# A change to a kernel

A Trainium2 kernel in raw Bass. Each change is traced through the code before it is run; then its result is given, and at the end why.

## The inputs

From the reference program:

~~~python
D_MODEL = 2048
BATCH = 1
SEQ = 256
DEPTH = 1
DEC_BATCH = 1
DEC_SEQ = 64
PAST_LEN = 256
CHUNK = 64
Q_BLOCK = 128
ATT_HEADS = 8
ATT_HD = 64
ATT_WIDTH = ATT_HEADS * 2 * ATT_HD
ROPE_DIM = ATT_HD // 4
ROPE_THETA = 500000.0
SSM_WIDTH = D_MODEL - ATT_WIDTH
SSM_P = 16
SSM_GROUPS = SSM_WIDTH // SSM_P
SSM_N = 64
DT_MIN = 0.001
DT_MAX = 0.1
IN_WIDTH = 3 * ATT_WIDTH + SSM_WIDTH
PEER_HEADS = 8
PEER_KEYS = 128
PEER_EXPERTS = PEER_KEYS * PEER_KEYS
PEER_QDIM = 256
PEER_HALF = PEER_QDIM // 2
PEER_TOPK = 16
PEER_BLOCK = 128
EPS = 1e-6
NEG_INF = -1e30
kernel_name = 'hymba_diffattn_s5_peer_stream_step'
~~~

The reference program's inputs, by name, type and shape:

~~~text
x_prompt: float32 [1, 256, 2048]
x_sample: float32 [1, 64, 2048]
cache_k: float32 [1, 1, 256, 8, 2, 64]
cache_v: float32 [1, 1, 256, 8, 128]
state_ssm_re: float32 [1, 1, 64, 64]
state_ssm_im: float32 [1, 1, 64, 64]
norm1_g: float32 [1, 2048]
w_in: float32 [1, 2048, 4096]
q_norm_g: float32 [1, 64]
k_norm_g: float32 [1, 64]
lambda_q1: float32 [1, 64]
lambda_k1: float32 [1, 64]
lambda_q2: float32 [1, 64]
lambda_k2: float32 [1, 64]
subln_g: float32 [1, 128]
ssm_a_re: float32 [1, 64, 64]
ssm_a_im: float32 [1, 64, 64]
ssm_log_dt: float32 [1, 64]
ssm_b_re: float32 [1, 64, 64, 16]
ssm_b_im: float32 [1, 64, 64, 16]
ssm_c_re: float32 [1, 64, 16, 64]
ssm_c_im: float32 [1, 64, 16, 64]
ssm_d: float32 [1, 1024]
w_glu: float32 [1, 1024, 1024]
b_glu: float32 [1, 1024]
w_out: float32 [1, 2048, 2048]
norm2_g: float32 [1, 2048]
w_peer_q: float32 [1, 2048, 2048]
peer_keys: float32 [1, 8, 2, 128, 128]
peer_u: float32 [1, 16384, 2048]
peer_v: float32 [1, 16384, 2048]
~~~

## The kernel

This version passes the check below. Parts that the changes do not touch are left out, as marked.

~~~python
import math
import numpy as np
import concourse.bass as bass
from concourse import mybir
from contextlib import ExitStack
F32 = mybir.dt.float32
F32R = mybir.dt.float32r
BF16 = mybir.dt.bfloat16
U32 = mybir.dt.uint32
I32 = mybir.dt.int32
ALU = mybir.AluOpType
ACT = mybir.ActivationFunctionType
AX = mybir.AxisListType
P = 128
D = 2048
T_PROMPT, T_SAMPLE = 256, 64
T = T_PROMPT + T_SAMPLE
TILES = [(0, 128), (128, 128), (256, 64)]
NT = len(TILES)
DC = D // P
COLS = 512
BLOCK = 2048
HEADS, HD = 8, 64
PAST = 256
SSM_P, GROUPS, SSM_N = 16, 64, 64
GP = GROUPS // 2
STEP = 8
CH_PROMPT, CH_SAMPLE = T_PROMPT // STEP, T_SAMPLE // STEP
CH = CH_PROMPT + CH_SAMPLE
SEG = CH_SAMPLE
SEGS = CH // SEG
PH, PK, TOPK = 8, 128, 16
HC = 2 * PH
EPS = 1e-6
LAM_INIT = 0.8 - 0.6 * math.exp(-0.3 * 0)
SLOTS = 4
SECS = [48, 48, 32]
SECTIONS = len(SECS)
SEC_AT = [sum(SECS[:s]) for s in range(SECTIONS)]
GI = 8
GCH = PK // GI
GT = 16
GTB = T // GT
LOW = -3.0e38
TWO_PI = (6.28125, 0.0019350051879882812, 3.0199159819e-07)
N_IN, N_GLU, N_OUT, N_PQ = 32, 4, 16, 16
B_IN, B_GLU = 0, N_IN
B_OUT = B_GLU + N_GLU
B_PQ = B_OUT + N_OUT
B_EXP = B_PQ + N_PQ
GATE_EXP = 23
GATE_FIRST, GATE_LAST = 25, 45
def gate_batches(block):
    blocks, total = GATE_LAST - GATE_FIRST + 1, T // 4
    return [m for m in range(total) if GATE_FIRST + m * blocks // total == block]
def build(nc, io):
    ctx = ExitStack()
    def sb(name, shape, dt=F32):
        return ctx.enter_context(nc.sbuf_tensor(name, shape, dt))
    def sem(name):
        return ctx.enter_context(nc.semaphore(name))
    with ctx:
        ARENA = 43590
# ... lines 64 to 66 left out
        with ExitStack() as front:
            arena = front.enter_context(nc.sbuf_tensor("arena", [P, ARENA], F32))
            small = front.enter_context(nc.sbuf_tensor("small", [P, 960], F32))
        with ExitStack() as front:
            xT = front.enter_context(nc.sbuf_tensor("xT", [P, DC, T], F32))[:, :, :]
        with ExitStack() as front:
            front.enter_context(nc.sbuf_tensor("arena_before_xn2T", [P, 12288], F32))
            xn2T = front.enter_context(nc.sbuf_tensor("xn2T", [P, DC, T], F32))[:, :, :]
# ... lines 75 to 78 left out
        psum = ctx.enter_context(nc.psum_tensor("psum", [P, 8, COLS], F32))
        used = [0]
        def stat(*dims):
            n = math.prod(dims)
            used[0] += n
            assert used[0] <= 960, used
            r = small[:, used[0] - n:used[0]]
            return r.rearrange("p (a b) -> p a b", a=dims[0]) if len(dims) == 2 else r
        def at(word, *dims):
            n = math.prod(dims)
            assert word + n <= ARENA, (word, dims)
            r = arena[:, word:word + n]
            if len(dims) == 2:
                return r.rearrange("p (a b) -> p a b", a=dims[0])
            if len(dims) == 3:
                return r.rearrange("p (a b c) -> p a b c", a=dims[0], b=dims[1])
            return r
        def spread(ap, *shape):
            return ap.broadcast_to(list(shape))
# ... lines 98 to 112 left out
        WX = [at(17408, GP, 128), at(21504, GP, 128)]
        tmp_big = at(0, GP, 128)
        bbar = [at(4096, 512), at(4608, 512)]
        PWR, PWI = at(14336, 9, GP), at(14624, 9, GP)
# ... lines 117 to 121 left out
        AJR, AJI = at(28160, 8, GP), at(28416, 8, GP)
        CA = [at(29696, GP, 128), at(25600, GP, 128)]
# ... lines 124 to 136 left out
        X = at(0, STEP * 1024)
        dprod = at(6464, GROUPS, SSM_P)
        Xg = at(14336, 2, 1024)
        UG = at(8192, GROUPS, CH)
        FS = at(14336, CH, 2 * GP)
        WTs = at(5440, 2, 512)
        HP = at(0, SEGS * (SEG + 1), 2 * GP).rearrange("p (s c) x -> p s c x", s=SEGS)
# ... lines 144 to 147 left out
        AR, AN = at(43040, SEG, 2 * GP), at(10752, SEG, 2 * GP)
        Y = at(17408, STEP * 1024)
# ... lines 150 to 156 left out
        sc = at(10240, NT, D)
        sc2 = at(16384, 4, PK)
        cand, cand2 = at(18432, PH, 256), at(16384, PH, 256)
        eq_k = at(18432, PH * TOPK, TOPK)
# ... lines 161 to 169 left out
        def ex(word, n, dt=F32):
            r = experts[:, word:word + n]
            return r if dt == F32 else r.bitcast(dt)
        H = ex(0, max(SECS) * T).rearrange("p (i t) -> p i t", i=max(SECS))
        gstream = [ex(15360 + GI * T * i, GI * T) for i in range(2)]
        acc = ex(20480, DC * T).rearrange("p (a b) -> p a b", a=DC)
        g_stage = [ex(20480 + GT * PK * i, GT * PK) for i in range(2)]
        oneB = [ex(24576 + 1024 * i, 1024).rearrange("p (t j) -> p t j", t=8) for i in range(2)]
        oneA = [ex(26624 + 1024 * i, 1024).rearrange("p (t j) -> p t j", t=8) for i in range(2)]
        gT, iT, jT = (ex(15360 + T * i, T) for i in range(3))
        x3 = ex(0, NT * D).rearrange("p (a b) -> p a b", a=NT)
        def a_block(s):
            return B_EXP + 2 * SEC_AT[s]
        def b_block(s, half):
            return a_block(s) + SECS[s] + half * SECS[s] // 2
        xd = x_parts[:, :, :, :].rearrange("p a d t -> p (a d t)").rearrange("p (d c) -> p d c", d=DC)
        LOW_AT = (384, 512, 320)
        def dense_part(p, j, n):
            t0 = LOW_AT[n] if p else TILES[n][0]
            return xd[:, 4 * j:4 * j + 4, t0:t0 + TILES[n][1]]
        def peer_part(p, j, n):
            t0, r = TILES[n]
            return x_parts[:, p, 4 * j:4 * j + 4, t0:t0 + r]
        fold = at(25600, COLS)
        def bank(b, n=COLS):
            return psum[:, b, 0:n]
        names = """consts x0 x1 x2 ssq var std xn tr1 xT x1_hi x1_lo mask ca dk
            slot0 slot1 slot2 slot3 in_mm in_out in_fold u_saved s5in
            lam_e lam s5dt s5exp s5sin s5w k7mm k7out k7st tz v_out k_out
            hvar hstd qk_ready qk_tr qkT  xg cache s_mm s_sm s_mx s_exp w_ready w_tr wT wT_part pv o_out
            ovar ostd o_ready xs ug_tr ug wt_tr wt f_mm f_out hp hc h_out y_mm y_gl y_save y_in0 y_in1
            yT_tr y_hi y_lo glu_mm glu_b glu_s s_ready mix_tr mix_hi mix_lo x_re out_mm out_x bg
            ssq2 var2 std2 xn2 tr2 xn2T keys x_hi qT sc_mm sc_out gmx gex picks pick_tr
            x_lo w_hi w_lo w_used iota_ps eqa one gs_mm gs_out gw0 gw1 gm0 gm1 h_g e_w g_lo g_hi e_o e_acc x_sv x_bk fin_tr fin y_out dve rec""".split()
        S = {n: sem(n) for n in names}
        class Chain:
            def __init__(self, eng, name):
                self.eng, self.sem, self.n = eng, S[name], 0
            def add(self, ins):
                self.n += 1
                ins.then_inc(self.sem, 1)
            def wait(self):
                self.eng.wait_ge(self.sem, self.n)
            def __call__(self, ins):
                self.add(ins)
                self.wait()
        block = ctx.enter_context(nc.Block())
        CONSTS = [(ident[:, :], io["ident"]), (g1, io["norm1_g"]), (g2, io["norm2_g"]),
                  (iota, io["iota"].partition_broadcast(P)), (rope, io["rope"]), (qk_g[:, 0, :], io["q_g"].partition_broadcast(P)),
                  (qk_g[:, 1, :], io["k_g"].partition_broadcast(P)), (sub_g, io["sub_g"].partition_broadcast(P)),
                  (h0[:, 0:GP], io["h0_re"]), (h0[:, GP:], io["h0_im"]), (dmask, io["dmask"]),
                  (skip, io["skip"])] + [
                      (lam_in[:, i, :], io[n].partition_broadcast(P)) for i, n in enumerate(("lq1", "lq2", "lk1", "lk2"))]
        S5IN = [(prm[:, 0, :], io["a_re"]), (prm[:, 1, :], io["a_im"]), (prm[:, 2, :], io["log_dt"])] + [
            (bcin[:, i, :], io[n]) for i, n in enumerate(("b_re", "b_im", "c_re", "c_im"))]
        ALL_CONSTS = 16 * len(CONSTS)
        @block.sync
        def _(sp):
            for n, (t0, r) in enumerate(TILES):
                sp.dma_start(x_tok[0:r, n, :], io["x"][t0:t0 + r, :]).then_inc(S[f"x{n}"], 16)
            def turn(source, first, base, i, free=True):
                for s in range(SLOTS):
                    src = io[source][bass.ds(i * SLOTS + (first + s), 1)].rearrange("o p n -> (o p) n")
                    if free:
                        sp.wait_ge(S["w_lo"], i * (4 * SLOTS) + 4 * (base + s - SLOTS + 1))
                    sp.dma_start(ring[:, s, :], src).then_inc(S[f"slot{s}"], 16)
            sp.wait_ge(S["x2"], 16)
# ... lines 237 to 284 left out
            for n, (t0, r) in enumerate(TILES):
                sp.dma_start(io["x_tmp"][t0:t0 + r, :], x2[0:r, n, :]).then_inc(S["x_sv"], 16)
            with sp.Fori(1, N_PQ // SLOTS) as i:
                turn("w_pq", 0, B_PQ, i)
            for s in range(SECTIONS):
                with sp.Fori(0, SECS[s] // SLOTS) as i:
                    turn("peer_u", SEC_AT[s], a_block(s), i)
                with sp.Fori(0, SECS[s] // SLOTS) as i:
                    turn("peer_v", SEC_AT[s], b_block(s, 0), i)
            sp.wait_ge(S["g_lo"], 2 * PK)
            sp.wait_ge(S["x_sv"], 16 * NT)
            for n, (t0, r) in enumerate(TILES):
                sp.dma_start(x3[0:r, n, :], io["x_tmp"][t0:t0 + r, :]).then_inc(S["x_bk"], 16)
            for n, (t0, r) in enumerate(TILES):
                sp.wait_ge(S["fin"], 4 * (n + 1))
                sp.dma_start(io["y"][t0:t0 + r, :], x3[0:r, n, :]).then_inc(S["y_out"], 16)
            sp.wait_ge(S["y_out"], 16 * NT)
        @block.gpsimd
        def _(pool):
# ... lines 304 to 306 left out
            def low_parts(first, end):
                with pool.Fori(first // SLOTS, end // SLOTS) as i:
                    for k in range(SLOTS):
                        for q in range(4):
                            pool.wait_ge(S["w_hi"], i * (4 * SLOTS) + (4 * k + q + 1))
                            pool.tensor_tensor(w_parts[:, q, 1, :], ring[:, k, 512 * q:512 * (q + 1)], w_parts[:, q, 0, :].bitcast(F32),
                                               ALU.subtract).then_inc(S["w_lo"], 1)
            low_parts(B_IN, B_IN + N_IN)
            pool.wait_ge(S["in_out"], 8 * NT)
# ... lines 316 to 318 left out
            def cols(ap):
                return ap.rearrange("p g (j n) -> p g j n", j=STEP)
            def steps(ap):
                return spread(ap.rearrange("p j g -> p g j").unsqueeze(3), *four)
            def chans(ap):
                return spread(ap.rearrange("p (g n) -> p g n", g=GP).unsqueeze(2), *four)
            rr, ri, cre, cim, ncim = steps(AJR), steps(AJI), chans(bcin[:, 2, :]), chans(bcin[:, 3, :]), chans(nci)
            pool.tensor_tensor(cols(CA[0]), rr, cre, ALU.mult).then_inc(S["ca"], 1)
# ... lines 327 to 351 left out
        def _(act):
# ... lines 353 to 361 left out
            def high_rows(j, part, ready, hi_s, src=None):
                for n, (t0, r) in enumerate(TILES):
                    m = NT * j + n
                    act.wait_ge(S[ready], m + 1)
                    rows = bank(4 + m % 4).rearrange("p (a b) -> p a b", a=4)[:, :, 0:r] if src is None else src[:, 4 * j:4 * j + 4, t0:t0 + r]
                    act.activation(part(0, j, n), rows, ACT.Copy).then_inc(S[hi_s], 1)
            def start_product(block, *rows):
                high_rows(0, *rows)
                high_rows(1, *rows)
                for b in range(1, 4):
                    high(0, block + b)
                    if b < 3:
                        high_rows(b + 1, *rows)
            def high(i, b, turn=SLOTS):
                k = b % SLOTS
                act.wait_ge(S[f"slot{k}"], i * (16 * turn // SLOTS) + 16 * (b // SLOTS + 1))
                for q in range(4):
                    if not (isinstance(i, int) and i == b == 0):
                        act.wait_ge(S["w_used"], i * (4 * turn) + (4 * b + q - 3))
                    act.activation(w_parts[:, q, 0, :], ring[:, k, 512 * q:512 * (q + 1)], ACT.Copy).then_inc(S["w_hi"], 1)
            high(0, B_IN)
            start_product(B_IN, dense_part, "xT", "x1_hi", xT)
# ... lines 384 to 392 left out
            def evac_in(i, c2):
                for n, (t0, r) in enumerate(TILES):
                    dst = proj[0:r, bass.ds(i, 1), n, c2 * COLS:(c2 + 1) * COLS].rearrange("p o n -> p (o n)")
                    act.wait_ge(S["in_mm"], i * (2 * NT) + (c2 * NT + n + 1))
                    act.activation(dst, psum[0:r, 3 * c2 + n, :] if n < 2 else psum[64:128, 3 * c2 + n, :], ACT.Copy).then_inc(S["in_out"], 1)
            for b in range(4, 8):
                high(0, b)
# ... lines 400 to 420 left out
            for n, (t0, r) in enumerate(TILES):
                for j in range(4):
                    act.wait_ge(S["qk_tr"], 4 * n + j + 1)
                    act.activation(qkT[:, 4 * j:4 * j + 4, t0:t0 + r],
                                   bank((4 * n + j) % 8).rearrange("p (a b) -> p a b", a=4)[:, :, 0:r], ACT.Copy).then_inc(S["qkT"], 1)
            keys_of = [128, 256, 320]
            def products_out(parity):
                act.wait_ge(S["k7mm"], parity + 1)
                act.activation(k7.rearrange("p (g c n) -> p c g n", c=2, n=SSM_P)[:, parity],
                               bank(5).rearrange("p (g n) -> p g n", g=GP), ACT.Copy).then_inc(S["k7out"], 1)
            def weights_T(u):
                n, h = divmod(u, HEADS)
                r, kk = TILES[n][1], keys_of[n]
                act.wait_ge(S["w_tr"], u + 1)
                if u >= 2:
                    act.wait_ge(S["pv"], u - 1)
                full = kk // P
                src = bank(4).rearrange("p (a b) -> p a b", a=4)
                act.activation(wT[:, u % 2, 0:full, 0:r], src[:, 0:full, 0:r], ACT.Copy).then_inc(S["wT"], 1)
                if kk % P:
                    act.activation(wT[0:64, u % 2, full, 0:r], src[0:64, full, 0:r], ACT.Copy).then_inc(S["wT_part"], 1)
            for u in range(NT * HEADS):
                n, h = divmod(u, HEADS)
# ... lines 444 to 455 left out
            for k in range(8):
                act.wait_ge(S["ug_tr"], k + 1)
                act.activation(UG[:, 8 * k:8 * k + 8, :], bank(k, 320).rearrange("p (a b) -> p a b", a=8), ACT.Copy).then_inc(S["ug"], 1)
            for q in range(16):
                act.wait_ge(S["wt_tr"], q + 1)
                if q >= 2:
                    act.wait_ge(S["f_mm"], q - 1)
                act.activation(WTs[:, q % 2, :], bank(6 + q % 2), ACT.Copy).then_inc(S["wt"], 1)
                if q in (2, 5, 8):
                    n, r = q // 3, TILES[q // 3][1]
# ... lines 466 to 499 left out
            def queries_out(c):
                act.wait_ge(S["w_used"], 4 * B_PQ + 16 * (c + 1))
                for k in range(4):
                    act.activation(qT[:, 4 * c + k, :], bank(4 * (c % 2) + k, T), ACT.Copy).then_inc(S["qT"], 1)
            def scores_out(c):
                for n, (t0, r) in enumerate(TILES):
                    act.wait_ge(S["sc_mm"], NT * c + n + 1)
                    act.activation(sc[0:r, n, COLS * c:COLS * (c + 1)], psum[0:r, 4 * (c % 2) + n, :], ACT.Copy).then_inc(S["sc_out"], 1)
            for b in range(4, N_PQ):
                high(0, B_PQ + b)
                if b % 4 == 0:
                    queries_out(b // 4 - 1)
                if b > 4 and b % 4 == 1:
                    scores_out(b // 4 - 1)
            high(0, a_block(0))
            queries_out(3)
            def gelu(s, i, k):
                act.wait_ge(S["w_used"], i * 16 + 4 * (a_block(s) + k + 1))
                act.activation(H[:, bass.ds(i * 4 + k, 1), :].rearrange("p o t -> p (o t)"), bank(k % 2, T),
                               ACT.Gelu_apprx_tanh).then_inc(S["h_g"], 1)
            def gates_out(m):
                tb, part = divmod(m, GT // 4)
                if part == 0 and tb >= 2:
                    act.wait_ge(S[f"gw{tb % 2}"], 16 * (tb // 2))
                act.wait_ge(S["gs_mm"], m + 1)
                stage = g_stage[tb % 2].rearrange("p (i t) -> p i t", t=GT)[:, :, 4 * part:4 * part + 4]
                act.activation(stage, bank(2 + m % 3).rearrange("p (t i) -> p i t", t=4), ACT.Copy).then_inc(S["gs_out"], 1)
                if part == GT // 4 - 1:
                    act.wait_ge(S["gs_out"], m + 1)
                    act.dma_start(io["g_tmp"][:, :, tb, :].rearrange("c p x -> p c x"),
                                  g_stage[tb % 2].rearrange("p (c x) -> p c x", c=GCH)).then_inc(S[f"gw{tb % 2}"], 16)
            def gates_in(c):
                if c >= 2:
                    act.wait_ge(S["e_w"], GI * (c - 1))
                act.dma_start(gstream[c % 2], io["g_tmp"][c].rearrange("p b x -> p (b x)")).then_inc(S[f"gm{c % 2}"], 16)
            act.wait_ge(S["x_sv"], 16 * NT)
            for s in range(SECTIONS):
                a, b0, n = a_block(s), b_block(s, 0), SECS[s]
                if s:
                    act.wait_ge(S["e_w"], SEC_AT[s])
                    act.wait_ge(S["g_lo"], 2 * SEC_AT[s])
                    high(0, a + 1)
                    gelu(s, 0, 0)
                    for k in range(2, SLOTS):
                        high(0, a + k)
                        gelu(s, 0, k - 1)
                    with act.Fori(1, n // SLOTS) as i:
                        for k in range(SLOTS):
                            high(i, a + k)
                            gelu(s, i + (-1 if k == 0 else 0), (k - 1) % SLOTS)
                    high(0, b0)
                    gelu(s, n // SLOTS - 1, SLOTS - 1)
                else:
                    for b in range(n):
                        high(0, a + b + 1)
                        gelu(0, 0, b)
                        if b == 0:
                            scores_out(3)
                        if b == GATE_EXP:
                            for t in range(NT):
                                r = TILES[t][1]
                                act.wait_ge(S["gmx"], t + 1)
                                act.activation(gate[0:r, t, :], gate[0:r, t, :], ACT.Exp).then_inc(S["gex"], 1)
                        for m in gate_batches(b):
                            gates_out(m)
                    act.wait_ge(S["gw0"], 16 * (GTB // 2))
                    act.wait_ge(S["gw1"], 16 * (GTB // 2))
                    gates_in(0)
                    gates_in(1)
                for k in range(n // 2):
                    if k:
                        high(0, b0 + k)
                    c = SEC_AT[s] // GI + k // 4
                    if k % 4 == 1 and 1 <= c < GCH - 1:
                        gates_in(c + 1)
                with act.Fori(n // 8, n // 4) as i:
                    for k in range(SLOTS):
                        high(i, b0 + k)
                if s + 1 < SECTIONS:
                    high(0, a_block(s + 1))
        @block.vector
        def _(dve):
            chain = Chain(dve, "dve")
            def tt(out, a, b, op):
                return dve.tensor_tensor(out, a, b, op)
            def var_of(dst, src, n):
                return dve.tensor_scalar(dst, src, 1.0 / n, EPS, ALU.mult, ALU.add)
            def norm_rows(src, dst, ssq_s, var_s, std_s, xn_s):
                for n, (t0, r) in enumerate(TILES):
                    dve.wait_ge(S[ssq_s], n + 1)
                    var_of(var[0:r, n:n + 1], ssq[0:r, n:n + 1], D).then_inc(S[var_s], 1)
                for n, (t0, r) in enumerate(TILES):
                    dve.wait_ge(S[std_s], n + 1)
                    chain(dve.reciprocal(rstd[0:r, n:n + 1], var[0:r, n:n + 1]))
                    dve.tensor_scalar(dst[0:r, n, :], src[0:r, n, :], rstd[0:r, n:n + 1], None, ALU.mult).then_inc(S[xn_s], 1)
            def folded(b):
                chain(dve.tensor_copy(fold[0:64, :], psum[64:128, b, :]))
                chain(tt(fold[0:64, :], psum[0:64, b, :], fold[0:64, :], ALU.add))
                return fold[0:64, :]
            def gain_out(j, dst, gain, tr_s, out_s):
                for n, (t0, r) in enumerate(TILES):
                    m = NT * j + n
                    dve.wait_ge(S[tr_s], m + 1)
                    tt(dst[:, 4 * j:4 * j + 4, t0:t0 + r], bank(4 + m % 4).rearrange("p (a b) -> p a b", a=4)[:, :, 0:r],
                       spread(gain[:, 4 * j:4 * j + 4].unsqueeze(2), P, 4, r), ALU.mult).then_inc(S[out_s], 1)
            def low_rows(j, parts, hi_s, lo_s, src=None):
                for n, (t0, r) in enumerate(TILES):
                    m = NT * j + n
                    rows = (bank(4 + m % 4).rearrange("p (a b) -> p a b", a=4)[:, :, 0:r] if src is None
                            else src[:, 4 * j:4 * j + 4, t0:t0 + r])
                    dve.wait_ge(S[hi_s], m + 1)
                    tt(parts(1, j, n), rows, parts(0, j, n).bitcast(F32), ALU.subtract).then_inc(S[lo_s], 1)
            def rows_out(dst, gain, tr_s, out_s, parts, hi_s, lo_s):
                for j in range(5):
                    if j < 4:
                        gain_out(j, dst, gain, tr_s, out_s)
                    if j:
                        low_rows(j - 1, parts, hi_s, lo_s, dst)
# ... lines 618 to 659 left out
            def times(outr, outi, ar, ai, br, bi, tmp):
                chain(tt(outr, ar, br, ALU.mult))
                chain(tt(tmp, ai, bi, ALU.mult))
                chain(tt(outr, outr, tmp, ALU.subtract))
                chain(tt(outi, ar, bi, ALU.mult))
                chain(tt(tmp, ai, br, ALU.mult))
                chain(tt(outi, outi, tmp, ALU.add))
# ... lines 667 to 674 left out
            def per_channel(ap):
                return spread(ap.unsqueeze(2), P, GP, SSM_P)
            def grp(ap):
                return ap.rearrange("p (g n) -> p g n", g=GP)
            times(grp(bbar[0]), grp(bbar[1]), per_channel(cr), per_channel(ci), grp(bcin[:, 0, :]), grp(bcin[:, 1, :]),
                  grp(tmp_big.rearrange("p a b -> p (a b)")[:, 0:512]))
            def fold_in(c):
                kind, c2 = divmod(c, 2)
                dst = proj[0:64, kind, 2, c2 * COLS:(c2 + 1) * COLS]
                dve.wait_ge(S["in_out"], NT * (c + 1))
                tt(dst, psum[0:64, 3 * c2 + 2, :], dst, ALU.add).then_inc(S["in_fold"], 1)
            four = (P, GP, STEP, SSM_P)
            def cols(ap):
                return ap.rearrange("p g (j n) -> p g j n", j=STEP)
            def steps(ap):
                return spread(ap.rearrange("p j g -> p g j").unsqueeze(3), *four)
            def chans(ap):
                return spread(grp(ap).unsqueeze(2), *four)
            qr, qi, br, bi = steps(PWR[:, 1:9, :]), steps(PWI[:, 1:9, :]), chans(bbar[0]), chans(bbar[1])
            for w, x, y, op in ((WX[0], br, bi, ALU.subtract), (WX[1], bi, br, ALU.add)):
# ... lines 695 to 715 left out
                def per_head(ap):
                    return spread(ap[0:r, :].rearrange("p (k h) -> p k h", k=2).unsqueeze(3), *heads)
# ... lines 718 to 737 left out
            def head_out(u):
                n, h = divmod(u, HEADS)
                r = TILES[n][1]
                dve.wait_ge(S["pv"], u + 1)
                dve.tensor_copy(o_tok[0:r, n, 128 * h:128 * h + 128], psum[0:r, 6 + u % 2, 0:128]).then_inc(S["o_out"], 1)
# ... lines 743 to 794 left out
            for n, (t0, r) in enumerate(TILES):
# ... lines 796 to 802 left out
                chain(dve.tensor_scalar(hr[0:r, 0:HEADS], hr[0:r, 0:HEADS], 1.0 - LAM_INIT, None, ALU.mult))
                chain(tt(o, o, spread(hr[0:r, 0:HEADS].unsqueeze(2), r, HEADS, 2 * HD), ALU.mult))
                tt(o, o, spread(sub_g[0:r].unsqueeze(1), r, HEADS, 2 * HD), ALU.mult).then_inc(S["o_ready"], 1)
            dve.wait_ge(S["f_mm"], 16)
            for ri in range(2):
# ... lines 808 to 814 left out
            with dve.Fori(0, SEG) as i:
                def slot(k):
                    return HP[:, :, bass.ds(i + k, 1), :].rearrange("p s o x -> p s (o x)")
                old = slot(0)
                add = FS.rearrange("p (s c) x -> p s c x", s=SEGS)[:, :, bass.ds(i, 1), :].rearrange("p s o x -> p s (o x)")
                tt(t1, old, spread(a8r.unsqueeze(1), P, SEGS, 2 * GP), ALU.mult).then_inc(S["rec"], 1)
                tt(t2[:, :, 0:GP], old[:, :, GP:], spread(a8n[:, 0:GP].unsqueeze(1), P, SEGS, GP), ALU.mult).then_inc(S["rec"], 1)
                tt(t2[:, :, GP:], old[:, :, 0:GP], spread(a8n[:, GP:].unsqueeze(1), P, SEGS, GP), ALU.mult).then_inc(S["rec"], 1)
                dve.wait_ge(S["rec"], i * 5 + 3)
                tt(t1, t1, t2, ALU.add).then_inc(S["rec"], 1)
                dve.wait_ge(S["rec"], i * 5 + 4)
                tt(slot(1), t1, add, ALU.add).then_inc(S["rec"], 1)
                dve.wait_ge(S["rec"], i * 5 + 5)
            dve.wait_ge(S["rec"], 5 * SEG)
            def carried(new, add, old, ar, an, u1, u2):
                chain.add(tt(u1, old, ar, ALU.mult))
                chain.add(tt(u2[..., 0:GP], old[..., GP:], an[..., 0:GP], ALU.mult))
                chain(tt(u2[..., GP:], old[..., 0:GP], an[..., GP:], ALU.mult))
                chain(tt(u1, u1, u2, ALU.add))
                chain(tt(new, u1, add, ALU.add))
# ... lines 835 to 840 left out
            carried(HP[:, 1:4, 1:SEG, :], HP[:, 1:4, 1:SEG, :], spread(HP[:, 1:4, 0:1, :], *inner),
                    spread(AR[:, 0:SEG - 1, :].unsqueeze(1), *inner), spread(AN[:, 0:SEG - 1, :].unsqueeze(1), *inner), far1, far2)
            dve.tensor_copy(HCt.rearrange("p x (s c) -> p x s c", s=SEGS),
                            HP[:, :, 0:SEG, :].rearrange("p s c x -> p x s c")).then_inc(S["hc"], 1)
# ... lines 845 to 871 left out
            norm_rows(x2, xn2, "ssq2", "var2", "std2", "xn2")
            rows_out(xn2T, g2, "tr2", "xn2T", peer_part, "x_hi", "x_lo")
            def top16(rows, values, value_of, index_of, rest_of, count):
                for k in range(count):
# ... lines 876 to 887 left out
            for c in range(4):
                for n, (t0, r) in enumerate(TILES):
                    dve.wait_ge(S["sc_out"], NT * c + n + 1)
                    at_c = slice(HC * n + 4 * c, HC * n + 4 * c + 4)
                    top16(r, lambda k: sc[0:r, n, PK * (4 * c + k):PK * (4 * c + k + 1)], lambda k: sv[0:r, HC * n + 4 * c + k, :],
                          lambda k: si[0:r, k, :], lambda k: sc2[0:r, k, :], 4)
                    chain(dve.tensor_copy(sif[0:r, at_c], si[0:r]))
            for n, (t0, r) in enumerate(TILES):
                four = (r, PH, TOPK, TOPK)
                s4 = sv[0:r, HC * n:HC * (n + 1)].rearrange("p (h c) k -> p h c k", c=2)
                f4 = sif[0:r, HC * n:HC * (n + 1)].rearrange("p (h c) k -> p h c k", c=2)
                chain(tt(cand[0:r].rearrange("p h (a b) -> p h a b", a=TOPK), spread(s4[:, :, 0, :].unsqueeze(3), *four),
                         spread(s4[:, :, 1, :].unsqueeze(2), *four), ALU.add))
                top16(r, lambda k: cand[0:r, k, :], lambda k: fv[0:r, k, :], lambda k: fp[0:r, k, :],
                      lambda k: cand2[0:r, k, :], PH)
                tt(gate[0:r, n, :].rearrange("p (h k) -> p h k", h=PH), fv[0:r], spread(fv[0:r, :, 0:1], r, PH, TOPK),
                   ALU.subtract).then_inc(S["gmx"], 1)
                fpu = fp[0:r].rearrange("p h k -> p (h k)")
                chain(dve.tensor_scalar(pa_u[0:r], fpu, 4, None, ALU.logical_shift_right))
                chain(dve.tensor_scalar(pb_u[0:r], fpu, 15, None, ALU.bitwise_and))
                for c, (pu, pf, pick) in enumerate(((pa_u, pa, pick_i), (pb_u, pb, pick_j))):
                    flat = pf[0:r].rearrange("p h k -> p (h k)")
                    chain(dve.tensor_copy(flat, pu[0:r]))
                    chain(tt(eq_k[0:r], spread(iota[0:r, 0:TOPK].unsqueeze(1), r, PH * TOPK, TOPK),
                             spread(flat.unsqueeze(2), r, PH * TOPK, TOPK), ALU.is_equal))
                    e4 = eq_k[0:r].rearrange("p (h k) a -> p h k a", h=PH)
                    chain(tt(e4, e4, spread(f4[:, :, c, :].unsqueeze(2), *four), ALU.mult))
                    chain(dve.tensor_reduce(pick[0:r, n, :], eq_k[0:r], AX.X, ALU.add))
            for n, (t0, r) in enumerate(TILES):
                dve.wait_ge(S["gex"], n + 1)
                g3 = gate[0:r, n, :].rearrange("p (h k) -> p h k", h=PH)
                chain(dve.tensor_reduce(gs[0:r], g3, AX.X, ALU.add))
                chain(dve.reciprocal(gs[0:r], gs[0:r]))
                tt(g3, g3, spread(gs[0:r].unsqueeze(2), r, PH, TOPK), ALU.mult).then_inc(S["picks"], 1)
                dve.wait_ge(S["picks"], n + 1)
            dve.tensor_copy(psum[:, 7, 0:PK], iota).then_inc(S["iota_ps"], 1)
            dve.wait_ge(S["pick_tr"], NT)
            for n, (t0, r) in enumerate(TILES):
                for k, dst in enumerate((gT, iT, jT)):
                    chain.add(dve.tensor_copy(dst[:, t0:t0 + r], psum[:, 4 + n, 128 * k:128 * k + r]))
            chain.wait()
            dve.wait_ge(S["iota_ps"], 1)
            all_keys = spread(psum[:, 7, 0:PK].unsqueeze(1), P, 8, PK)
            eqA = psum[:, 5:7, :].rearrange("p b (t j) -> p (b t) j", t=4)
            for e in range(T // 8):
                eight = slice(8 * e, 8 * e + 8)
                jj, ii, gg = (spread(w[:, eight].unsqueeze(2), P, 8, PK) for w in (jT, iT, gT))
                if e >= 2:
                    dve.wait_ge(S["gs_mm"], 2 * (e - 1))
                if e:
                    dve.wait_ge(S["one"], 2 * e)
                tt(eqA, all_keys, ii, ALU.is_equal).then_inc(S["eqa"], 1)
                tt(oneB[e % 2], all_keys, jj, ALU.is_equal).then_inc(S["one"], 1)
                dve.wait_ge(S["eqa"], e + 1)
                tt(oneA[e % 2], eqA, gg, ALU.mult).then_inc(S["one"], 1)
            def h_split(h, done, k, used):
                hi, lo = h_parts[:, k % 2, 0, :], h_parts[:, k % 2, 1, :]
                if used is not None:
                    dve.wait_ge(S["w_used"], used)
                dve.tensor_scalar(hi, h, 1.0, None, ALU.mult).then_inc(S["g_hi"], 1)
                dve.wait_ge(S["g_hi"], done)
                tt(lo, h, hi.bitcast(F32), ALU.subtract).then_inc(S["g_lo"], 1)
            def weighted(s, k):
                g = SEC_AT[s] + k
                c = g // GI
                h = H[:, k, :]
                if g % GI == 0:
                    dve.wait_ge(S[f"gm{c % 2}"], 16 * (c // 2 + 1))
                dve.wait_ge(S["h_g"], g + 1)
                gate_k = gstream[c % 2].rearrange("p (b i t) -> p b i t", i=GI, t=GT)[:, :, g % GI, :]
                tt(h.rearrange("p (b t) -> p b t", t=GT), h.rearrange("p (b t) -> p b t", t=GT), gate_k, ALU.mult).then_inc(S["e_w"], 1)
                dve.wait_ge(S["e_w"], g + 1)
                h_split(h, 2 * SEC_AT[s] + k + 1, k, 4 * b_block(s, 0) + 2 * (k - 1) if k >= 2 else None)
            def again(s, i, k):
                h = H[:, bass.ds(i * 8 + k, 1), :].rearrange("p o t -> p (o t)")
                h_split(h, i * 8 + (2 * SEC_AT[s] + SECS[s] + k + 1), k, i * 16 + (4 * b_block(s, 1) + 2 * (k - 1)))
            for s in range(SECTIONS):
                for k in range(SECS[s]):
                    weighted(s, k)
                again(s, 0, 0)
                for half in range(2):
                    for k in range(8):
                        if k % 4 == 3:
                            dve.wait_ge(S["w_used"], 4 * b_block(s, half) + 2 * SECS[s] - 1 + k // 4)
                        else:
                            dve.wait_ge(S["e_o"], 6 * (2 * s + half) + k - k // 4 + 1)
                        a = acc[:, 8 * half + k, :]
                        if s == 0:
                            dve.tensor_copy(a, bank((k + 2) % 8, T)).then_inc(S["e_acc"], 1)
                        else:
                            tt(a, bank((k + 2) % 8, T), a, ALU.add).then_inc(S["e_acc"], 1)
                    if half == 0:
                        for k in range(1, 8):
                            again(s, 0, k)
                        with dve.Fori(1, SECS[s] // 8) as i:
                            for k in range(8):
                                again(s, i, k)
            dve.wait_ge(S["x_bk"], 16 * NT)
            for n, (t0, r) in enumerate(TILES):
                for j in range(4):
                    dve.wait_ge(S["fin_tr"], 4 * n + j + 1)
                    xx = x3[0:r, n, COLS * j:COLS * (j + 1)]
                    tt(xx, psum[0:r, (4 * n + j) % 8, :], xx, ALU.add).then_inc(S["fin"], 1)
        @block.tensor
        def _(pe):
            def transposes(src_of, ready, tr, out, quads):
                for n, (t0, r) in enumerate(TILES):
                    pe.wait_ge(S[ready], n + 1)
                    for j in range(quads):
                        m = quads * n + j
                        if m >= 8:
                            pe.wait_ge(S[out], m - 7)
                        for k in range(4):
                            ins = pe.transpose(psum[:, m % 8, 128 * k:128 * k + r], src_of(n, r, 4 * j + k), ident[0:r, 0:r])
                        ins.then_inc(S[tr], 1)
            def rows_T(j, src_of, ready, tr, out):
                for n, (t0, r) in enumerate(TILES):
                    m = NT * j + n
                    if ready:
                        pe.wait_ge(S[ready], n + 1)
                    if m >= 4:
                        pe.wait_ge(S[out], m - 3)
                    for k in range(4):
                        ins = pe.transpose(psum[:, 4 + m % 4, 128 * k:128 * k + r], src_of(n, r, 4 * j + k), ident[0:r, 0:r])
                    ins.then_inc(S[tr], 1)
            def rows_ahead(b, lo_s, *rows):
                if b == 0:
                    rows_T(0, *rows)
                if b < 3:
                    rows_T(b + 1, *rows)
                pe.wait_ge(S[lo_s], NT * (b + 1))
            def dense(i, g0, per_chunk, chunks, mm, out, first=False, ahead=None, fold_s=None):
                for c in range(chunks):
                    for dc in range(4 * per_chunk):
                        q = dc % 4
                        if ahead and c == q == 0:
                            ahead(dc // 4)
                        pe.wait_ge(S["w_lo"], i * (4 * chunks * per_chunk) + (4 * (g0 + c * per_chunk) + dc + 1))
                        for n, (t0, r) in enumerate(TILES):
                            if dc == 0 and not (first and c < 2):
                                pe.wait_ge(S[out], i * (NT * chunks) + (NT * (c - 2) + n + 1))
                                if fold_s and n == 2:
                                    pe.wait_ge(S[fold_s], i * chunks + (c - 1))
                            start, stop = dc == 0, dc == 4 * per_chunk - 1
# ... lines 1032 to 1043 left out
                        if not stop:
                            ins.then_inc(S["w_used"], 1)
                        else:
                            pe.wait_ge(S[mm], i * (NT * chunks) + NT * (c + 1))
                            pe.sem_inc(S["w_used"], 1)
            pe.wait_ge(S["consts"], ALL_CONSTS)
            dense(0, B_IN, 4, 2, "in_mm", "in_out", first=True, ahead=lambda b: rows_ahead(
# ... lines 1051 to 1074 left out
            def key_blocks(n):
                return [min(P, keys_of[n] - a) for a in range(0, keys_of[n], P)]
            def weights_T(u):
                n, r, b = u // HEADS, TILES[u // HEADS][1], u % 2
                pe.wait_ge(S["w_ready"], u + 1)
                if u:
                    pe.wait_ge(S["wT"], u)
                if u > 2 * HEADS:
                    pe.wait_ge(S["wT_part"], u - 2 * HEADS)
                for k, w in enumerate(key_blocks(n)):
                    ins = pe.transpose(psum[0:w, 4, 128 * k:128 * k + r], sm[u % 3][0:r, 0, 128 * k:128 * k + w], ident[0:r, 0:r])
                ins.then_inc(S["w_tr"], 1)
# ... lines 1087 to 1102 left out
            def s5_products(u):
                parity, part = divmod(u, units // 2)
                pr = slice(64 * parity, 64 * parity + 64)
                if u == units // 2:
                    pe.wait_ge(S["k7out"], 1)
                for gp in range(3 * part, min(3 * part + 3, GP)):
                    out = psum[:, 5, 16 * gp:16 * gp + 16]
                    pe.matmul(out, WX[0][pr, gp, :], bcin[pr, 2, 16 * gp:16 * gp + 16], start=True, stop=False)
                    ins = pe.matmul(out, WX[1][pr, gp, :], nci[pr, 16 * gp:16 * gp + 16], start=False, stop=True)
                    if gp == GP - 1:
                        ins.then_inc(S["k7mm"], 1)
# ... lines 1114 to 1133 left out
            def state_matrices(q):
                if q >= 2:
                    pe.wait_ge(S["wt"], q - 1)
                for k in range(4):
                    ins = pe.transpose(psum[:, 6 + q % 2, 128 * k:128 * k + 128], WX[k % 2][:, 2 * q + k // 2, :], ident[:, :])
                ins.then_inc(S["wt_tr"], 1)
            def state_inputs(q):
                pe.wait_ge(S["wt"], q + 1)
                for k in range(8):
                    gp, ri, par = 2 * q + k // 4, (k // 2) % 2, k % 2
                    ins = pe.matmul(psum[64 * par:64 * par + 64, 3 * ri + gp // 12, CH * (gp % 12):CH * (gp % 12) + CH],
                                    WTs[:, q % 2, 128 * (2 * (k // 4) + ri) + 64 * par:128 * (2 * (k // 4) + ri) + 64 * par + 64],
                                    UG[:, 2 * gp + par, :], start=True, stop=True)
                ins.then_inc(S["f_mm"], 1)
# ... lines 1148 to 1155 left out
            def own_inputs(q, k):
                g = 8 * (q // 2) + 2 * k + q % 2
                pe.matmul(psum[0:CH, q % 8, 128 * k:128 * k + 128], UG[:, g, :], Tg[:, :, g, :], start=k == 0, stop=False)
# ... lines 1159 to 1176 left out
            def y_ahead(b):
                pe.wait_ge(S[f"y_in{b}"], 16 * NT)
                rows_T(b, lambda n, r, dc: y_tok[0:r, n, 128 * dc:128 * (dc + 1)], None, "yT_tr", "y_lo")
                pe.wait_ge(S["y_lo"], NT * (b + 1))
# ... lines 1181 to 1187 left out
            def product(out, q, column, moving, start, stop):
                c = slice(column, column + 128)
                pe.matmul(out, w_parts[:, q, 0, c], moving(0), start=start, stop=False)
                pe.matmul(out, w_parts[:, q, 0, c], moving(1), start=False, stop=False)
                return pe.matmul(out, w_parts[:, q, 1, c], moving(0), start=False, stop=stop)
            def key_scores(c):
                pe.wait_ge(S["qT"], 4 * (c + 1))
                for n, (t0, r) in enumerate(TILES):
                    for j in range(4):
                        hc = 4 * c + j
                        ins = pe.matmul(psum[0:r, 4 * (c % 2) + n, 128 * j:128 * j + 128], qT[:, hc, t0:t0 + r],
                                        keys[:, 128 * hc:128 * (hc + 1)], start=True, stop=True)
                    ins.then_inc(S["sc_mm"], 1)
            pe.wait_ge(S["keys"], 16)
            for c in range(4):
                for b in range(4):
                    if c == 0:
                        rows_ahead(b, "x_lo", lambda n, r, dc: xn2[0:r, n, 128 * dc:128 * (dc + 1)], "xn2", "tr2", "xn2T")
                    if c and b == 1:
                        key_scores(c - 1)
                    for q in range(4):
                        pe.wait_ge(S["w_lo"], 4 * B_PQ + 16 * c + 4 * b + q + 1)
                        for k in range(4):
                            if c >= 2 and b == q == k == 0:
                                pe.wait_ge(S["sc_out"], NT * (c - 1))
                            ins = product(psum[:, 4 * (c % 2) + k, 0:T], q, 128 * k, lambda p: x_parts[:, p, 4 * b + q, :],
                                          b == q == 0, b == q == 3)
                        ins.then_inc(S["w_used"], 1)
            pe.wait_ge(S["sc_out"], 3 * NT)
            def spread_gates(m):
                pe.wait_ge(S["one"], 2 * (m // 2 + 1))
                if m >= 3:
                    pe.wait_ge(S["gs_out"], m - 2)
                for t in range(4):
                    k = 4 * (m % 2) + t
                    ins = pe.matmul(psum[:, 2 + m % 3, PK * t:PK * (t + 1)], oneB[m // 2 % 2][:, k, :], oneA[m // 2 % 2][:, k, :],
                                    start=True, stop=True)
                ins.then_inc(S["gs_mm"], 1)
            for s in range(SECTIONS):
                n = SECS[s]
                def block_in(i, b, free=True):
                    if free:
                        pe.wait_ge(S["h_g"], i * 4 + (SEC_AT[s] + b - 1))
                    for q in range(4):
                        pe.wait_ge(S["w_lo"], i * 16 + (4 * (a_block(s) + b) + q + 1))
                        for d in range(4):
                            dc = 4 * q + d
                            ins = product(bank(b % 2, T), q, 128 * d, lambda p: x_parts[:, p, dc, :], dc == 0, dc == DC - 1)
                        ins.then_inc(S["w_used"], 1)
                if s == 0:
                    for b in range(n):
                        block_in(0, b, b >= 2)
                        if b == 0:
                            key_scores(3)
                        if b == GATE_EXP + 1:
                            for t in range(NT):
                                r = TILES[t][1]
                                pe.wait_ge(S["picks"], t + 1)
                                for k, src in enumerate((gate, pick_i, pick_j)):
                                    ins = pe.transpose(psum[:, 4 + t, 128 * k:128 * k + r], src[0:r, t, :], ident[0:r, 0:r])
                                ins.then_inc(S["pick_tr"], 1)
                        for m in gate_batches(b):
                            spread_gates(m)
                    pe.wait_ge(S["gs_out"], 4 * GTB)
                else:
                    pe.wait_ge(S["e_acc"], 16 * s)
                    with pe.Fori(0, n // SLOTS) as i:
                        for b in range(SLOTS):
                            block_in(i, b)
                for half in range(2):
                    def experts_out(i, first=False, last=False):
                        for k in range(SLOTS):
                            for q in range(4):
                                ii = q // 2
                                if q % 2 == 0:
                                    pe.wait_ge(S["g_lo"], i * 8 + (2 * SEC_AT[s] + n * half + 2 * k + ii + 1))
                                pe.wait_ge(S["w_lo"], i * 16 + (4 * (b_block(s, half) + k) + q + 1))
                                start, stop = first and k == ii == 0, last and k == 3 and ii == 1
                                for d in range(4):
                                    dd = 4 * (q % 2) + d
                                    if start and half == 0 and dd >= 6:
                                        pe.wait_ge(S["h_g"], SEC_AT[s] + n - (7 - dd))
                                    if start and half:
                                        pe.wait_ge(S["e_acc"], 16 * s + dd + 1)
                                    ins = product(bank((dd + 2) % 8, T), q, 128 * d, lambda p: h_parts[:, ii, p, :], start, stop)
                                    if stop and d < 3:
                                        ins.then_inc(S["e_o"], 1)
                                ins.then_inc(S["w_used"], 1)
                    experts_out(0, first=True)
                    with pe.Fori(1, n // 8 - 1) as i:
                        experts_out(i)
                    experts_out(n // 8 - 1, last=True)
            for n, (t0, r) in enumerate(TILES):
                for j in range(4):
                    m = 4 * n + j
                    if m == 0:
                        pe.wait_ge(S["e_acc"], 16 * SECTIONS)
                    if m >= 8:
                        pe.wait_ge(S["fin"], m - 7)
                    for k in range(4):
                        ins = pe.transpose(psum[0:r, m % 8, 128 * k:128 * k + 128], acc[:, 4 * j + k, t0:t0 + r], ident[:, :])
                    ins.then_inc(S["fin_tr"], 1)
def stream(w, order=None):
    rows, columns = w.shape
    b = w.reshape(rows // COLS, 4, P, columns // COLS, COLS).transpose(3, 0, 2, 1, 4)
    if order is not None:
        b = b[order]
    return np.ascontiguousarray(b.reshape(-1, P, BLOCK))
def states(a):
    a = a.reshape(GP, 2, SSM_N, *a.shape[2:])
    return np.ascontiguousarray(np.moveaxis(a, 0, 2).reshape(P, GP, *a.shape[3:]).reshape(P, -1))
def kernel(**inputs):
# ... lines 1300 to 1316 left out
    skip = np.concatenate([np.zeros((P - SSM_P, GROUPS), np.float32), a["ssm_d"][0].reshape(GROUPS, SSM_P).T])
    u = a["peer_u"][0].reshape(PK, P, DC, P)
    v = a["peer_v"][0].reshape(PK // 2, 2, P, 2, 1024)
    v = [v[SEC_AT[s] // 2:(SEC_AT[s] + SECS[s]) // 2].transpose(3, 0, 2, 1, 4).reshape(SECS[s], P, BLOCK) for s in range(SECTIONS)]
    arrays = {
# ... lines 1322 to 1336 left out
        "w_glu": stream(a["w_glu"][0]), "w_out": stream(a["w_out"][0]), "w_pq": stream(a["w_peer_q"][0]),
        "peer_u": u.transpose(0, 3, 2, 1).reshape(PK, P, BLOCK),
        "peer_v": np.concatenate(v),
    }
    arrays = {k: np.ascontiguousarray(v) for k, v in arrays.items()}
    nc = bacc.Bacc("TRN2", target_bir_lowering=False, num_devices=1)
    io = {k: nc.dram_tensor(f"in_{k}", v.shape, F32, kind="ExternalInput").ap() for k, v in arrays.items()}
    outs = {"y": (T, D), "k_all": (T, 1024), "v_all": (T, 1024), "states": (P, 2, 2 * GP)}
    for k, shape in outs.items():
        io[k] = nc.dram_tensor(f"out_{k}", shape, F32, kind="ExternalOutput").ap()
    for k, n in (("u_tmp", 1024), ("y_tmp", 1024), ("x_tmp", D)):
        io[k] = nc.dram_tensor(k, (T, n), F32, kind="Internal").ap()
    io["g_tmp"] = nc.dram_tensor("g_tmp", (GCH, P, GTB, GI * GT), F32, kind="Internal").ap()
# ... lines 1350 to 1357 left out
~~~

## The check

Each version is built for the chip and then run in the instruction-level simulator with its race detector on. The run must end, and the outputs must be finite and agree with the reference within bounds. A version can fail by a data race, a semaphore race, a deadlock, NaN or inf, wrong values, a read of memory that it has not written, or a refusal by the build. The simulator fills memory that was never written with NaN and refuses most reads of bytes that still belong to an earlier tile. The race detector takes semaphore waits and drains, with what follows from them, as order. Queue order serves between TensorE's matmuls and transposes, except in the row-tile case below; on another engine it does not order a compute instruction's write after an earlier compute instruction's read, whatever the distance. It also counts as data races, when nothing orders them, two engines on one PSUM bank and 32-partition quadrant, reads included; two matmuls from different row tiles of one tiling mode into one bank and quadrant; and two Pool instructions in which different Q7 cores both read or both write the same 16 partitions, the cores being counted from each operand's start partition. A wait on an engine's compute instruction covers its earlier compute instructions. Most reads of SBUF or PSUM bytes last written under another tensor's name are refused, padding included.

## Change 1, to the kernel above

~~~diff
--- before.py
+++ after.py
@@ -200,7 +200,7 @@
             ovar ostd o_ready xs ug_tr ug wt_tr wt f_mm f_out hp hc h_out y_mm y_gl y_save y_in0 y_in1
             yT_tr y_hi y_lo glu_mm glu_b glu_s s_ready mix_tr mix_hi mix_lo x_re out_mm out_x bg
             ssq2 var2 std2 xn2 tr2 xn2T keys x_hi qT sc_mm sc_out gmx gex picks pick_tr
-            x_lo w_hi w_lo w_used iota_ps eqa one gs_mm gs_out gw0 gw1 gm0 gm1 h_g e_w g_lo g_hi e_o e_acc x_sv x_bk fin_tr fin y_out dve rec""".split()
+            x_lo w_hi w_lo w_used iota_ps eqa one g_scaled gs_mm gs_out gw0 gw1 gm0 gm1 h_g e_w g_lo g_hi e_o e_acc x_sv x_bk fin_tr fin y_out dve rec""".split()
         S = {n: sem(n) for n in names}
         class Chain:
             def __init__(self, eng, name):
@@ -528,6 +528,10 @@
                     act.wait_ge(S["gs_out"], m + 1)
                     act.dma_start(io["g_tmp"][:, :, tb, :].rearrange("c p x -> p c x"),
                                   g_stage[tb % 2].rearrange("p (c x) -> p c x", c=GCH)).then_inc(S[f"gw{tb % 2}"], 16)
+            def gates_on(e):
+                act.wait_ge(S["eqa"], e + 1)
+                for t in range(8):
+                    act.activation(oneA[e % 2][:, t, :], oneA[e % 2][:, t, :], ACT.Copy, scale=gT[:, 8 * e + t:8 * e + t + 1]).then_inc(S["g_scaled"], 1)
             def gates_in(c):
                 if c >= 2:
                     act.wait_ge(S["e_w"], GI * (c - 1))
@@ -560,6 +564,9 @@
                                 r = TILES[t][1]
                                 act.wait_ge(S["gmx"], t + 1)
                                 act.activation(gate[0:r, t, :], gate[0:r, t, :], ACT.Exp).then_inc(S["gex"], 1)
+                        for m in gate_batches(b + 1):
+                            if m % 2 == 0:
+                                gates_on(m // 2)
                         for m in gate_batches(b):
                             gates_out(m)
                     act.wait_ge(S["gw0"], 16 * (GTB // 2))
@@ -928,18 +935,13 @@
             chain.wait()
             dve.wait_ge(S["iota_ps"], 1)
             all_keys = spread(psum[:, 7, 0:PK].unsqueeze(1), P, 8, PK)
-            eqA = psum[:, 5:7, :].rearrange("p b (t j) -> p (b t) j", t=4)
             for e in range(T // 8):
                 eight = slice(8 * e, 8 * e + 8)
-                jj, ii, gg = (spread(w[:, eight].unsqueeze(2), P, 8, PK) for w in (jT, iT, gT))
+                jj, ii = (spread(w[:, eight].unsqueeze(2), P, 8, PK) for w in (jT, iT))
                 if e >= 2:
                     dve.wait_ge(S["gs_mm"], 2 * (e - 1))
-                if e:
-                    dve.wait_ge(S["one"], 2 * e)
-                tt(eqA, all_keys, ii, ALU.is_equal).then_inc(S["eqa"], 1)
+                tt(oneA[e % 2], all_keys, ii, ALU.is_equal).then_inc(S["eqa"], 1)
                 tt(oneB[e % 2], all_keys, jj, ALU.is_equal).then_inc(S["one"], 1)
-                dve.wait_ge(S["eqa"], e + 1)
-                tt(oneA[e % 2], eqA, gg, ALU.mult).then_inc(S["one"], 1)
             def h_split(h, done, k, used):
                 hi, lo = h_parts[:, k % 2, 0, :], h_parts[:, k % 2, 1, :]
                 if used is not None:
@@ -1215,7 +1217,8 @@
                         ins.then_inc(S["w_used"], 1)
             pe.wait_ge(S["sc_out"], 3 * NT)
             def spread_gates(m):
-                pe.wait_ge(S["one"], 2 * (m // 2 + 1))
+                pe.wait_ge(S["one"], m // 2 + 1)
+                pe.wait_ge(S["g_scaled"], 4 * (m + 1))
                 if m >= 3:
                     pe.wait_ge(S["gs_out"], m - 2)
                 for t in range(4):
~~~

### Trace

1. The hunks in order.
   - Hunk 1 adds the semaphore name `g_scaled`.
   - Hunk 2 adds `gates_on(e)` on ScalarE: a wait on `eqa`, then eight in-place `ACT.Copy` activations over `oneA[e % 2][:, t, :]`, with `scale` a [P, 1] slice of `gT`, each adding 1 to `g_scaled`.
   - Hunk 3 calls `gates_on(m // 2)` for the even `m` in `gate_batches(b + 1)`, before the `gates_out(m)` loop over `gate_batches(b)`.
   - Hunk 4 (VectorE) drops `eqA` (PSUM banks 5 and 6), the multiply by `gg`, the wait on `eqa` and the wait on `one`. The first compare now writes `oneA[e % 2]` and increments `eqa`; `one` grows by 1 per `e` instead of 2.
   - Hunk 5 (TensorE): `spread_gates(m)` waits for `one` at `m // 2 + 1` and for `g_scaled` at `4 * (m + 1)`.

2. Semaphore count. The printed `names` come to roughly 135 with `g_scaled`. The Trainium skill gives 256 per NeuronCore, of which some are reserved, and the extra name fits.

3. Operand legality. `oneA` and `gT` are fp32 tiles in `experts`, in SBUF. The Trainium skill's ScalarE page lets the scale be a per-partition [128, 1] pointer operand. The slice `gT[:, 8 * e + t:8 * e + t + 1]` has that shape. Its largest column is 8*39+7 = 319, below T = 320. The operands are legal.

4. Who writes `gT` before ScalarE reads it? VectorE runs `chain.add(dve.tensor_copy(dst[:, t0:t0 + r], ...))` for the three tiles, then `chain.wait()`. Only after that does it issue the compare that increments `eqa`. ScalarE waits for `eqa` at `e + 1`, so the `gT` bytes are complete. The `oneA` bytes come from the very compare that carries the increment. No unwritten read and no race here.

5. Are the `g_scaled` thresholds right? ScalarE is its only incrementer.
   - m = 0 needs slices 0 to 3 of e = 0: the wait is 4, met by the fourth activation.
   - m = 1 needs slices 4 to 7: the wait is 8.
   - m = 40 uses e = 20, slices 0 to 3: 8*20 + 4 = 164 = 4*41.
   - m = 79 waits for 320 = 8*40.

   For `oneB`, `one` reaches e + 1 after `oneB[e % 2]` is written, and the wait is `m // 2 + 1`. All of them match.

6. Reuse of `oneA[e % 2]` and `oneB[e % 2]`. For e = 2 VectorE waits for `gs_mm` at 2, so the matmuls of m = 0 and 1 are complete. Those waited for `g_scaled` at 8, so the ScalarE reads and writes of `oneA[0]` are complete too. In general the wait `2 * (e - 1)` covers m up to 2e-3, which is both batches of e-2. The removed wait on `one` protected the old `eqA` scratch against the multiply, and both are gone. The removed wait on `eqa` protected the same scratch. The buffers are ordered by data.

7. PSUM banks. The TensorE output goes to `2 + m % 3`, that is banks 2 to 4, and ScalarE evacuates them. VectorE reads bank 7 through `all_keys`. Banks 5 and 6 lose a user. Could m = 2 into bank 4 meet VectorE's read of the transposed picks there? It waits for `one` at 2, which follows `chain.wait()` on those copies. No collision.

8. Is there a cycle created by the order inside ScalarE's block loop? The batches come from `GATE_FIRST + m * blocks // total` = 25 + floor(21m/80).
   - Block 25: m = 0..3 (21*3 = 63).
   - Block 26: m = 4..7 (21*7 = 147).
   - Block 27: m = 8..11.
   - Block 30: m = 20..22.
   - Block 45 ends at m = 79.

   `gate_batches(24)` is empty.

9. ScalarE at b = 24: `gate_batches(25)` has even members 0 and 2, so `gates_on(0)` and `gates_on(1)` run. These need `eqa` at 1 and 2. VectorE's `if e >= 2` skips the `gs_mm` wait for both.
   - VectorE must first pass `pick_tr` at NT. TensorE issues those transposes at b == GATE_EXP + 1 = 24, after `block_in(0, 24)`.
   - The weights of block 24 were converted by `high(0, a + 24)` at ScalarE's b = 23, and the `gex` exponentials also belong to b = 23.

   Nothing here waits for something later on ScalarE. `g_scaled` reaches 16 and `gs_out` is 0.

10. ScalarE at b = 25: `high(0, a + 26)` and `gelu(0, 0, 25)` come first. The latter needs only TensorE's block 25, which precedes its `spread_gates` calls. Then `gate_batches(26)` = 4..7 gives `gates_on(2)` and `gates_on(3)`.
   - `gates_on(2)` waits for `eqa` at 3. VectorE at e = 2 waits for `gs_mm` at 2, so for m = 0 and 1. TensorE has them free: `one` 1, `g_scaled` 4 and 8, and no `gs_out` wait below m = 3. This passes, and `g_scaled` reaches 24.
   - `gates_on(3)` waits for `eqa` at 4. VectorE at e = 3 executes `dve.wait_ge(S["gs_mm"], 2 * (e - 1))`, that is 4, so m = 3 must complete.

11. TensorE at m = 3: `one` at 2 and `g_scaled` at 16 are met. Then `if m >= 3: pe.wait_ge(S["gs_out"], m - 2)` waits for 1. The only increment of `gs_out` is in `gates_out`, and its first call is `gates_out(0)` in block 25, placed after the whole `gates_on` loop. Could an earlier block have supplied it? No: `gate_batches(24)` is empty, and before block 25 there are no batches.

12. The cycle is closed:
   - ScalarE holds at `eqa` >= 4 before `gates_out(0)`.
   - VectorE holds at `gs_mm` >= 4 before the compare of e = 3.
   - TensorE holds at `gs_out` >= 1 before the matmul of m = 3.

   Each value is then final: `eqa` 3, `gs_mm` 3, `gs_out` 0. The waits stand in each engine's own instruction stream, so no timing changes the outcome. The old code had no ScalarE work between the compares and `gates_out`, so `gates_out(0)` was reached with `gs_mm` at 1.

13. Remaining places. GpSimd's `w_lo` work for block 26 can proceed but feeds none of the three. Later blocks have the same shape (at b = 26, `gates_on(5)` would need `gs_mm` 8 and m = 7 would need `gs_out` 5, with only 4 evacuated), but they are never reached. In-place activations write disjoint `t` slices, so ScalarE has no hazard with itself there.

14. Weighing. The data ordering of `oneA`, `oneB`, `gT` and the banks holds in steps 4 to 7, and the arithmetic would be the same product. The one fault found is the three-engine wait cycle of step 12, certain on every schedule at ScalarE's block 25. The forecast is that the run stops in a deadlock before any gate batch is evacuated.

Verdict before the run: it deadlocks (chance of passing: 2 in 100).

### Result

The version deadlocked.

~~~text
DeadlockException: Deadlock detected!
simulate(): machine quiescent with 46 timeline(s) still parked — deadlock:
  core 0 I-12589: parked on SemWait { wait: SyncWait { sync_type: semaphore, id: 209, ant_name: Some("gs_out"), wait_mode: sem_ge_imm, wait_value: Some(1), wait_reg: None }, receive_overhead_ns: 29 }
  core 0 I-19185: parked on SemWait { wait: SyncWait { sync_type: semaphore, id: 202, ant_name: Some("w_lo"), wait_mode: sem_ge_reg, wait_value: None, wait_reg: Some("SP_tmp_356") }, receive_overhead_ns: 0 }
  core 0 I-2378: parked on SemWait { wait: SyncWait { sync_type: semaphore, id: 205, ant_name: Some("eqa"), wait_mode: sem_ge_imm, wait_value: Some(4), wait_reg: None }, receive_overhead_ns: 8 }
[cut]
~~~

## Trying a fix

Step 12 found this cycle: the parked `gs_out` wait for 1 is TensorE's at m = 3, and the `eqa` wait for 4 is ScalarE's in `gates_on(3)`. The repair must let `gates_out(0)` run first; swapping the two loops does this and keeps the look-ahead.

~~~diff
--- before.py
+++ after.py
@@ -565,9 +565,9 @@
                                 act.wait_ge(S["gmx"], t + 1)
                                 act.activation(gate[0:r, t, :], gate[0:r, t, :], ACT.Exp).then_inc(S["gex"], 1)
+                        for m in gate_batches(b):
+                            gates_out(m)
                         for m in gate_batches(b + 1):
                             if m % 2 == 0:
                                 gates_on(m // 2)
-                        for m in gate_batches(b):
-                            gates_out(m)
                     act.wait_ge(S["gw0"], 16 * (GTB // 2))
                     act.wait_ge(S["gw1"], 16 * (GTB // 2))
~~~

Block 25 now evacuates m = 0 to 3 using the scaling done at block 24, so `eqa` 4 can follow. The tightest case is block 30, ending at m = 22: `gates_on(13)` needs `gs_mm` 24, hence TensorE's m = 23 in block 31, whose weights and scaling are already issued. Buffer reuse and the `gT` reads before `gates_in(0)` stay ordered through `gs_mm`. The remaining risk is a hidden fault in the scaled copies. Chance of passing: 90 in 100.

The patched version passed the check.

The run confirms that swapping the loops cures the fault; the patched version was not run on a chip. It gives up starting the next block's scaling ahead of the current block's drains, but keeps the look-ahead and the multiply on ScalarE. "The tightest case is block 30" names one of eight: blocks 31 to 33 and 40 to 43 reach one TensorE batch ahead as well. No other place needs mending.

## Why change 1 failed

The code's own waits decide this: `gates_on(e)` may stand only behind the `gates_out` calls that its compare needs. The compare of e waits for batch 2e-3, and that batch waits for `gs_out` at 2e-5.

The original kernel had the same `gs_mm` and `gs_out` waits, but ScalarE waited for nothing from VectorE's one-hot loop ahead of `gates_out`.

A chip would hang too (not run): these are semaphore waits in three instruction streams, and the Trainium skill's debugging page names unsatisfiable waits as a cause of hangs.

The trace in hindsight. The forecast was right, and by the real cause. Steps 10 to 12 decided it. The third leg, `gs_mm` at 4, follows from the code alone.

Step 2 is false: "roughly 135". The printed `names` with `g_scaled` come to 127. The count still fits.

The batch lists of step 8, the `g_scaled` thresholds of step 5 and the block 26 figures of step 13 recount correctly. Step 13's "Later blocks have the same shape" is too broad: at blocks 34, 35 and 44 the furthest compare needs `gs_out` at 35, 39 and 73, which the earlier blocks' `gates_out` calls alone would have supplied, and block 45 has no `gates_on` call. The pass of the patched version shows that the data ordering of steps 4 to 7, whose lines the patch leaves alone, satisfies the checker. No second fault showed, and the verdict used no left-out line.

To carry over. When a new stage is put on the engine that also drains a ring of buffers, find the furthest item it waits for and count how many drains the producer needs before it. Those drains must stand earlier in that engine's own stream.
